# A change to a kernel

A Trainium2 kernel in raw Bass. Each change is traced through the code before it is run; then its result is given, and at the end why.

## The inputs

From the reference program:

~~~python
D_MODEL = 2048
BATCH = 1
SEQ = 256
DEPTH = 2
HEAD_DIM = 128
DN_HEADS = 6
DN_CONV = 4
DN_CHUNK = 64
POOL_WINDOWS = (2, 4, 8, 16)
POOL_GROUPS = 4
POOL_GROUP_DIM = 128
SWA_HEADS = 6
SWA_KV_HEADS = 2
SWA_WINDOW = 128
SWA_BLOCK = 128
ROPE_THETA = 10000.0
D_FF = 5632
FFN_CONV = 3
NORM_EPS = 1e-6
DN_W = DN_HEADS * HEAD_DIM
POOL_W = POOL_GROUPS * POOL_GROUP_DIM
SWA_W = SWA_HEADS * HEAD_DIM
SWA_KV_W = SWA_KV_HEADS * HEAD_DIM
MIX_W = DN_W + POOL_W + SWA_W
IN_SIZES = (3 * DN_W, DN_W, DN_HEADS, DN_HEADS, POOL_W, SWA_W, SWA_KV_W, SWA_KV_W)
IN_W = int(sum(IN_SIZES))
IN_OFFSETS = tuple(int(v) for v in np.cumsum(IN_SIZES)[:-1])
kernel_name = "hybrid_parallel_heads_deltanet_pool_swa"
_drawn_inputs = setup_inputs
def setup_inputs(seed: int = 0) -> dict:
    key = jax.random.key(seed)
    ks = jax.random.split(key, 24)
    f32 = jnp.float32
    def nrm(k, shape, scale):
        return jax.random.normal(k, shape, f32) * scale
    def gain(k, shape):
        return 1.0 + 0.02 * jax.random.normal(k, shape, f32)
    x = jax.random.normal(ks[0], (BATCH, SEQ, D_MODEL), f32)
    offs = jax.random.randint(ks[1], (BATCH, 1), 0, 1024)
    positions = (offs + jnp.arange(SEQ)[None, :]).astype(jnp.int32)
    dt = jnp.exp(jax.random.uniform(ks[2], (DEPTH, DN_HEADS), f32, math.log(1e-3), math.log(1e-1)))
    return {
        "x": x,
        "positions": positions,
        "norm_mix_pre": gain(ks[3], (DEPTH, D_MODEL)),
        "w_in": nrm(ks[4], (DEPTH, D_MODEL, IN_W), D_MODEL ** -0.5),
        "dn_conv_w": nrm(ks[5], (DEPTH, DN_CONV, 3 * DN_W), DN_CONV ** -0.5),
        "dn_a_log": jnp.log(jax.random.uniform(ks[6], (DEPTH, DN_HEADS), f32, 1.0, 16.0)),
        "dn_dt_bias": dt + jnp.log(-jnp.expm1(-dt)),
        "dn_norm_w": gain(ks[7], (DEPTH, HEAD_DIM)),
        "pool_w": nrm(ks[8], (DEPTH, POOL_GROUPS, POOL_GROUP_DIM, POOL_GROUP_DIM), POOL_GROUP_DIM ** -0.5),
        "pool_scale": gain(ks[9], (DEPTH, POOL_W)),
        "swa_sinks": nrm(ks[10], (DEPTH, SWA_HEADS), 1.0),
        "w_out": nrm(ks[11], (DEPTH, MIX_W, D_MODEL), MIX_W ** -0.5),
        "norm_mix_post": gain(ks[12], (DEPTH, D_MODEL)),
        "norm_ffn_pre": gain(ks[13], (DEPTH, D_MODEL)),
        "ffn_w_up": nrm(ks[14], (DEPTH, D_MODEL, 2 * D_FF), D_MODEL ** -0.5),
        "ffn_conv_w": nrm(ks[15], (DEPTH, FFN_CONV, 2 * D_FF), FFN_CONV ** -0.5),
        "ffn_conv_b": nrm(ks[16], (DEPTH, 2 * D_FF), 0.01),
        "ffn_w_down": nrm(ks[17], (DEPTH, D_FF, D_MODEL), D_FF ** -0.5),
        "norm_ffn_post": gain(ks[18], (DEPTH, D_MODEL)),
    }
def setup_inputs(seed=0):
    import zlib
    import numpy as np
    out = dict(_drawn_inputs(seed))
    spreads = {}
    factors = {'dn_norm_w': 3.948, 'pool_scale': 3.342, 'ffn_conv_b': 4.825, 'norm_ffn_post': 3.385}
    for name, (base, spread) in spreads.items():
        noise = np.random.default_rng([zlib.crc32(name.encode()), seed]).standard_normal(out[name].shape)
        drawn = base * np.exp(spread * noise) if base else spread * noise
        out[name] = jnp.asarray(drawn.astype(out[name].dtype))
    for name, factor in factors.items():
        out[name] = (out[name] * factor).astype(out[name].dtype)
    return out
~~~

## The kernel

This version passes the check below. Parts that the changes do not touch are left out, as marked.

~~~python
from contextlib import ExitStack
import concourse.bass as bass
import itertools
import numpy as np
from concourse import mybir
F32 = mybir.dt.float32
F32R = mybir.dt.float32r
I32 = mybir.dt.int32
ALU = mybir.AluOpType
ACT = mybir.ActivationFunctionType
AX = mybir.AxisListType
P = 128
D = 2048
T = 256
# ... lines 15 to 21 left out
CH = 64
# ... lines 23 to 62 left out
TURNED = tuple([(a, 0), (b, 0)] + [(bank, n) for bank in rest for n in range(2)]
# ... lines 64 to 76 left out
R_FB = R_FC + FFN_TAPS * 2 * FT
R_ALL = R_FB + 2 * FT
FROWS = R_ALL - R_ONE
C_ID, C_U, C_LS, C_BD = 0, P, 2 * P, 3 * P
C_SWA = 4 * P
C_COR = C_SWA + 3 * P
C_INVF = C_COR + NPOOL * 16
C_SGN = C_INVF + 1
C_ALL = C_SGN + 1
def constants():
    c = np.zeros((P, C_ALL), np.float32)
    i, j = np.arange(P)[:, None], np.arange(P)[None, :]
    same = (i // CH) == (j // CH)
    c[:, C_ID:C_ID + P] = i == j
    c[:, C_U:C_U + P] = same & (i <= j)
    c[:, C_LS:C_LS + P] = same & (i > j)
    c[:, C_BD:C_BD + P] = same
    far = np.float32(-1e30)
    c[:, C_SWA:C_SWA + P] = np.where(j <= i, 0, far)
    c[:, C_SWA + P:C_SWA + 2 * P] = np.where(j > i, 0, far)
    c[:, C_SWA + 2 * P:C_SWA + 3 * P] = np.where(j <= i, 0, far)
    for g, w in enumerate(WINDOWS):
        c[:, C_COR + 16 * g:C_COR + 16 * (g + 1)] = w / np.minimum(np.arange(16) + 1, w)
    freq = (1.0 / np.float32(10000.0) ** (np.arange(0, HD, 2, dtype=np.float32) / np.float32(HD))).astype(np.float32)
    c[:, C_INVF] = np.concatenate([freq, freq])
    c[:, C_SGN] = np.where(np.arange(P) < HD // 2, 1, -1)
    return c
def trunk(nc, a, out):
    with ExitStack() as ctx:
        def sb(name, shape, dt=F32):
            return ctx.enter_context(nc.sbuf_tensor(name, shape, dt))
        used = {}
        def sem(name):
            if name not in used:
                used[name] = ctx.enter_context(nc.semaphore(name))
            return used[name]
        x = sb("x", [P, TT, D])
        h_both = sb("h_both", [P, KT, 2, T], F32R)
        h_hi, h_lo = h_both[:, :, 0, :], h_both[:, :, 1, :]
        raw = sb("raw", [P, 2, 4096])
        w_hi = sb("w_hi", [P, 5, 1024], F32R)
        w_lo = sb("w_lo", [P, 5, 1024], F32R)
        gw = sb("gw", [P, GW_ALL])
        gw_hi = sb("gw_hi", [P, GW_ALL], F32R)
        gw_lo = sb("gw_lo", [P, GW_ALL], F32R)
        gate_rows = sb("gate_rows", [P, T])
        act_t = sb("act_t", [P, FT, T])
        scr = sb("scratch", [P, 18, 512])
        const = sb("const", [P, C_ALL])
        cos_t = sb("cos_t", [P, T])
        sin_t = sb("sin_t", [P, T])
        par_all = sb("par", [P, DEPTH, R_ALL])
        pool_w = sb("pool_w", [P, NPOOL, P])
        heads_all = sb("heads", [P, DEPTH, 3, DN_H])
        small = sb("small", [P, 64])
        gate = sb("gate", [P, 7, DN_H, TT])
        gate_g = sb("gate_g", [P, 7, 4])
        gtmp = sb("gtmp", [P, 4, DN_H, TT])
        ba = sb("ba", [P, TT, NBA])
        vec = sb("vec", [P, 11, 4])
        soft = sb("soft", [P, 4, REP, 2])
        mhalf = sb("mhalf", [P, 16])
        inv_rms = sb("inv_rms", [P, T])
        scaled = sb("scaled", [P, 2, 2, T])
        gate_half = scaled[:, 0, 0, :]
        ps = ctx.enter_context(nc.psum_tensor("ps", [P, 8, 512], F32))
        ident = const[:, C_ID:C_ID + P]
        upper = const[:, C_U:C_U + P]
        lower = const[:, C_LS:C_LS + P]
        block = const[:, C_BD:C_BD + P]
        inv_pair = inv_rms[:].unsqueeze(1).broadcast_to([P, 2, T])
        h_tok = scr[:, 0:8, :].rearrange("p a (b n) -> p (a b n)", b=1).rearrange("p (t d) -> p t d", t=TT)
        w_post = scr[:, 8:12, :]
        squares = scr[:, 12:16, :]
        y_ab = scr[:, 16:18, :].rearrange("p a (b n) -> p a b n", b=2)
        half = scr[:, 0:2, :].rearrange("p a (b n) -> p a b n", b=2)
        summed = scr[:, 2:4, :].rearrange("p a (b n) -> p a b n", b=2)
        (q_s, k_s, v_s, z_s, attn, _, _, kbeg, kdec, vb, pw, resid, u_m, e1, e2, vs, gb, eg_row) = (
            scr[:, i, :] for i in range(18))
        inv, o_m, low_m = v_s, e1, e1
        v_new, state = vs[:, 0:256], vs[:, 256:512]
        wq = scr[:, 5:7, :].rearrange("p a (m n) -> p (a m) n", m=2).rearrange("p m (c n) -> p m c n", c=4)
        w_of, qd_of = wq[:, :, 0:4:3, :], wq[:, :, 1:3, :]
        RESID_BANKS, STEP_BANKS = (3, 2), (6, 5)
        def chunk(ap, c):
            return mats(ap)[CH * c:CH * (c + 1), :, CH * c:CH * (c + 1)]
        def places(i, c):
            n = (5 - 2 * c) * CH
            flat_scr = scr[:, :, :].rearrange("p a n -> p (a n)")[:, i * 512 + CH * c:i * 512 + CH * c + 2 * n]
            return flat_scr.rearrange("p (h b n) -> p h b n", h=2, n=CH)[:, :, 0:3:2, :]
        def halves(ap):
            return ap.rearrange("p (m c n) -> p m c n", m=4, c=2)
        def state_bank(c):
            return 2 if c else 6
        rope_x, roped = scr[:, 0:2, :].rearrange("p a (b n) -> p (a b) n", n=T), scr[:, 2:4, :].rearrange("p a (b n) -> p (a b) n", n=T)
        v_tok = scr[:, 5, 0:T]
        prob, prob_t = scr[:, 6:9, 0:3 * P], scr[:, 9:12, 0:3 * P]
        rows1 = act_t[:, T_DN, :].rearrange("p (l n) -> p l n", l=DEPTH)
        rows2 = act_t[:, T_DN + 1:T_DN + 4, :].rearrange("p a n -> p (a n)").rearrange("p (l b n) -> p l b n", l=DEPTH, b=3)
        flat = act_t[:, T_QKV:T_Z, :].rearrange("p a n -> p (a n)")
        win = [flat[:, i * NPOOL * (T + 16):(i + 1) * NPOOL * (T + 16)].rearrange("p (g n) -> p g n", g=NPOOL)
               for i in range(2)]
        def mats(ap):
            return ap.rearrange("p (m n) -> p m n", m=4)
        def over(vec4):
            return vec4.unsqueeze(2).broadcast_to([P, 4, P])
        w_in = a["w_in"].rearrange("l (k p) n -> l p k n", p=P)
        w_up = a["ffn_w_up"].rearrange("l (k p) n -> l p k n", p=P)
        w_out = a["w_out"].rearrange("l (k p) n -> l p k n", p=P)
        w_down = a["ffn_w_down"].rearrange("l (k p) n -> l p k n", p=P)
        raw_a = raw[:, :, :].rearrange("p s (k n) -> p s k n", n=256)
        raw_b = raw[:, :, :].rearrange("p s (k n) -> p s k n", n=D)
        landed = [sem("landed0"), sem("landed1")]
        hi_done, lo_done, sub_used = sem("hi_done"), sem("lo_done"), sem("sub_used")
        def at(l):
            return slice(l, l + 1)
        def own(q, s):
            return 4 if s == 0 and q in (1, P_UP) else s
        def slot(l, q):
            return (l + q) % 2
        def landed_by(l, q, j=0):
            extra = 48 * min(max((q - P_OUT) // 2 + 1, 0), N_OUT // 2)
            return 16 * ((l * (PAIRS - 1) + q - 1) // 2 + 1) + 48 * (N_OUT // 2) * l + 16 * j + extra
        def out_sub(u):
            kind, xp = OUT_SUBS[u]
            return P_OUT + u // 4, u % 4, kind, xp
        def raw_part(l, q, s):
            n = s % 2 * 2 + s // 2 if q >= P_DOWN else s
            return raw[:, slot(l, q), n * 1024:(n + 1) * 1024]
        def hold(eng, s, value):
            eng.wait_ge(s, value)
            eng.sem_inc(sem("passed"), 1)
        blk = ctx.enter_context(nc.Block())
        def bank_of(f, t, c):
            return BANKS[f][t][c]
        def up_bank(ab, i):
            return 3 * (ab % 2) + (1 if ab % 2 else 2) * i
        GATE_BANK, RMS_BANK = 2, 6
        def wait_x(eng, l, f, t, c):
            if l > 0 or f > 0:
                eng.wait_ge(sem(f"x_new{t}"), 8 * l + 4 * f - 3 + c)
            else:
                eng.wait_ge(sem(f"x_in{t}{c}"), 16)
        def turned(f, k):
            b, n = TURNED[f][k]
            return ps[:, b, n * T:(n + 1) * T]
        def turned_count(l, f, k):
            return 9 * (2 * l + f) + (k + 1 if k < 2 else k // 2 + 2)
        def up_pair(ab, n):
            b, step = up_bank(ab, 0), 1 if ab % 2 else 2
            return ps[:, b:b + step + 1:step, n:n + T]
        A_PAIRS = N_IN + N_UP
        def sub_count(l, q, j=0):
            return l * SUBS + (8 if q == 1 else 12 if q == 0 else 8 * j + (4 * q + 8))
        def gates_act(act, l):
            act.wait_ge(sem("gate_x"), l + 1)
            act.activation(gtmp[:, 1], gtmp[:, 0], ACT.Abs).then_inc(sem("gate_abs"), 1)
            act.drain()
            act.activation(gtmp[:, 1], gtmp[:, 1], ACT.Exp, scale=-1.0)
            act.activation(gtmp[:, 2], ba[:, :, 0:DN_H].rearrange("p t h -> p h t"), ACT.Exp, scale=-1.0)
            act.activation(heads_all[:, l, 0, :], heads_all[:, l, 0, :], ACT.Exp)
            act.drain()
            act.activation(gtmp[:, 1], gtmp[:, 1], ACT.Ln, bias=1.0).then_inc(sem("gate_ln"), 1)
        def decays_act(act, l):
            act.wait_ge(sem("gate_sums"), l + 1)
            act.activation(gate[:, 3], gate[:, 1], ACT.Exp)
            act.activation(gate[:, 4], gtmp[:, 3], ACT.Exp)
# ... lines 244 to 281 left out
        def delta_act(act, l, g, more, begin, ahead, last=False):
# ... lines 283 to 286 left out
            for c in range(2):
                act.activation(halves(e1)[:, :, 1 - c, :], halves(q_s)[:, :, c, :],
# ... lines 289 to 302 left out
            for k in range(5):
                act.wait_ge(sem("residual"), 5 * v - 4 + k)
                for c in range(2):
                    act.activation(chunk(resid, c), chunk(ps[:, RESID_BANKS[c], :], c),
# ... lines 307 to 316 left out
            act.wait_ge(sem("attn_ready"), v)
# ... lines 318 to 322 left out
            for c in range(2):
                r = slice(CH * (1 - c), CH * (2 - c))
                act.activation(e2[r, :], ps[r, state_bank(c), :], ACT.Square).then_inc(sem("o_squared"), 1)
            for c in range(2):
                r = slice(CH * (1 - c), CH * (2 - c))
# ... lines 328 to 365 left out
        def swa_dve(dve, l, kv, more, finish, taps):
# ... lines 367 to 388 left out
            for b, sl in ((0, slice(0, P)), (1, slice(P, 3 * P))):
# ... lines 390 to 395 left out
            if kv + 1 < SWA_KV:
                rope_dve(dve, l, kv + 1)
            more(4, 5)
            taps(0)
            dve.wait_ge(sem("pv_done"), v)
            dve.tensor_copy(act_t[:, T_SQ + 3 * kv:T_SQ + 3 * kv + 2, :].rearrange("p a n -> p (a n)"), ps[:, 3, :])
            dve.tensor_copy(act_t[:, T_SQ + 3 * kv + 2, :], ps[:, 4, 0:T])
            dve.drain().then_inc(sem("swa_out"), 1)
            more(6, 7)
            finish(1)
        def delta_dve(dve, l, g, more, finish, taps, windowed=None, second=3):
            v = l * NG + g + 1
            last = windowed is not None
            dve.drain()
            dve.tensor_copy(gate_g[:], gate[:, :, bass.ds(2 * g, 2), :].rearrange("p v h t -> p v (h t)"))
            dve.drain()
            G, GC, BETA, EG, KD = (gate_g[:, i, :] for i in range(5))
            dve.tensor_copy(mats(gb), over(G)).then_inc(sem("g_spread"), 1)
            dve.wait_ge(sem("k_squared"), v)
            dve.tensor_reduce(vec[:, 1, :], mats(e2), AX.X, ALU.add)
            dve.tensor_tensor(vec[:, 6, :], BETA, EG, ALU.mult)
            dve.drain()
            dve.tensor_scalar(vec[:, 1, :], vec[:, 1, :], EPS, None, ALU.add)
            dve.drain().then_inc(sem("k_ms"), 1)
            more(0)
            dve.tensor_tensor(mats(kdec), mats(ps[:, 3, :]), over(KD), ALU.mult)
            dve.wait_ge(sem("k_rs"), v)
            dve.tensor_tensor(vec[:, 2, :], vec[:, 3, :], vec[:, 3, :], ALU.mult)
            dve.tensor_tensor(vec[:, 7, :], BETA, vec[:, 3, :], ALU.mult)
            dve.drain()
            dve.tensor_tensor(vec[:, 6, :], vec[:, 6, :], vec[:, 2, :], ALU.mult)
            dve.scalar_tensor_tensor(vec[:, 10, :], BETA, -1.0, vec[:, 2, :], ALU.mult, ALU.mult)
            dve.drain()
            dve.tensor_tensor(mats(kbeg), mats(ps[:, 3, :]), over(vec[:, 6, :]), ALU.mult)
            dve.wait_ge(sem("kv_turned"), 2 * v)
            dve.tensor_tensor(mats(vb), mats(ps[:, 4, :]), over(vec[:, 7, :]), ALU.mult)
            dve.drain().then_inc(sem("scaled"), 1)
            more(1)
            dve.wait_ge(sem("gc_rows"), v)
            dve.tensor_tensor(mats(gb), mats(ps[:, 2, :]), over(GC), ALU.subtract)
            dve.drain()
            dve.tensor_scalar(e1, gb, 0.0, None, ALU.max)
            dve.tensor_scalar(e2, gb, 0.0, None, ALU.min)
            dve.drain().then_inc(sem("decay_arg"), 1)
            dve.tensor_scalar(vec[:, 4, :], ps[:, 5, 0:4], -2.0 * EPS * HD, EPS * EPS * HD, ALU.mult, ALU.add)
            more(2)
            dve.wait_ge(sem("decayed"), v)
            for m in range(4):
                em = mats(e1)[:, m, :]
                dve.scalar_tensor_tensor(em, em, vec[:, 10, m:m + 1], lower, ALU.mult, ALU.mult)
            dve.drain()
            dve.wait_ge(sem("kk_done"), v)
            dve.tensor_tensor(pw, ps[:, 6, :], e1, ALU.mult).then_inc(sem("n_ready"), 1)
            dve.drain()
            dve.tensor_tensor(mats(low_m), ident.unsqueeze(1).broadcast_to([P, 4, P]), mats(pw), ALU.subtract)
            dve.wait_ge(sem("n_turned"), v)
            dve.tensor_tensor(mats(inv), mats(ps[:, 5, :]), ident.unsqueeze(1).broadcast_to([P, 4, P]),
                              ALU.add).then_inc(sem("inv_ready"), 2)
            more(3)
            finish(0)
            dve.tensor_tensor(mats(e2), mats(e2), upper.unsqueeze(1).broadcast_to([P, 4, P]), ALU.mult)
            dve.wait_ge(sem("eg_spread"), v)
            dve.tensor_tensor(qd_of, halves(q_s), halves(eg_row), ALU.mult)
            for k in range(5):
                more(4 + k)
                if 1 <= k < DN_TAPS:
                    taps(0, (k,))
                dve.wait_ge(sem("inv_product"), 5 * v - 4 + k)
                for c in range(2):
                    dve.scalar_tensor_tensor(chunk(inv, c), chunk(inv, c), 2.0, chunk(ps[:, STEP_BANKS[c], :], c),
                                             ALU.mult, ALU.subtract).then_inc(sem("inv_ready"), 1)
                dve.drain()
                if k == 0:
                    dve.drain()
                    dve.wait_ge(sem("qk_done"), v)
                    dve.tensor_tensor(attn, ps[:, 7, :], e2, ALU.mult).then_inc(sem("attn_ready"), 1)
                if k == second:
                    finish(1)
            more(9)
            taps(1)
            dve.memset(state, 0.0)
            more(10)
            dve.wait_ge(sem("w_done"), v)
            dve.tensor_copy(w_of, ps[:, 7, :].rearrange("p (m c n) -> p m c n", m=4, c=2))
            dve.drain().then_inc(sem("state_ready"), 2)
            finish(2)
            dve.wait_ge(sem("u_copied"), v)
            for n in range(4):
                t, c = n // 2, n % 2
                for h in range(2):
                    m, b = 2 * h + t, c ^ h
                    r = slice(CH * b, CH * (b + 1))
                    dve.wait_ge(sem("ws_done"), 8 * v - 7 + 2 * n + h)
                    dve.tensor_tensor(v_new[r, h * P:(h + 1) * P], mats(u_m)[r, m, :],
                                      mats(ps[r, state_bank(b), :])[:, m, :],
                                      ALU.subtract).then_inc(sem("v_new_ready"), 1)
                if last and n == 0:
                    more(11)
                if not last and n < 3:
                    taps(2, (1 + n,))
                if not last and n == 3:
                    more(11)
                if n < 3:
                    for h in range(2):
                        dve.wait_ge(sem("state_add"), 6 * v - 5 + 2 * n + h)
                        sh = state[:, h * P:(h + 1) * P]
                        dve.scalar_tensor_tensor(sh, sh, gate_g[:, 5 + (c ^ h), 2 * h + t:2 * h + t + 1],
                                                 ps[:, 3 + 4 * h, 0:P], ALU.mult,
                                                 ALU.add).then_inc(sem("state_ready"), 1)
                    dve.drain()
            if last:
                more(12)
                windowed()
            dve.wait_ge(sem("o_squared"), 2 * v)
            dve.tensor_reduce(vec[:, 8, :], mats(e2), AX.X, ALU.add)
            dve.drain()
            dve.scalar_tensor_tensor(vec[:, 8, :], vec[:, 8, :], 1.0 / HD, vec[:, 4, :], ALU.mult, ALU.add)
            dve.drain().then_inc(sem("o_ms"), 1)
            more(13 if last else 12)
            dve.wait_ge(sem("o_rs"), v)
            dve.wait_ge(sem("o_copied"), 2 * v)
            dve.tensor_tensor(mats(o_m), mats(o_m), over(vec[:, 9, :]), ALU.mult).then_inc(sem("o_ready"), 1)
            more(*((14, 15) if last else (13, 14, 15)))
            finish(3)
            dve.wait_ge(sem("o_turned"), v + 1)
            made = act_t[:, bass.ds(2 * g + T_DN, 2), :].rearrange("p a (t c n) -> p a t c n", t=2, c=2)
            o_of, z_of = (ap.rearrange("p (a t c n) -> p a t c n", a=2, t=2, c=2) for ap in (ps[:, 7, :], z_s))
            for c in range(2):
                dve.scalar_tensor_tensor(made[:, 0, :, c, :], o_of[:, 0, :, 1 - c, :], par_all[:, l, R_DNW:R_DNW + 1],
                                         z_of[:, 0, :, c, :], ALU.mult, ALU.mult)
            dve.scalar_tensor_tensor(made[:, 1], o_of[:, 1], par_all[:, l, R_DNW:R_DNW + 1], z_of[:, 1],
                                     ALU.mult, ALU.mult)
            dve.drain().then_inc(sem("delta_out"), 1)
        def gates_pe(pe, l):
            pe.wait_ge(sem("gate_g_ready"), l + 1)
            gm = gate[:, 0].rearrange("p h t -> p (h t)")
            chunk0, chunk1 = (block[:, CH * c:CH * c + 1].broadcast_to([P, P]) for c in range(2))
            for i, w in enumerate((upper, block, chunk0, chunk1)):
                ins = pe.matmul(ps[:, 7, 12 * i:12 * (i + 1)], w, gm, start=True, stop=True)
            ins.then_inc(sem("gate_summed"), 1)
        def swa_pe(pe, l, kv, more):
            v = l * SWA_KV + kv + 1
            pe.wait_ge(sem("swa_out"), v)
            pe.wait_ge(sem("evacuated"), l * A_PAIRS + 5)
            for t in range(TT):
                ins = pe.transpose(ps[:, 2, t * P:(t + 1) * P], act_t[:, T_SV + kv, t * P:(t + 1) * P], ident)
            ins.then_inc(sem("v_turned"), 1)
            pe.wait_ge(sem("roped"), v)
            for i in range(REP):
                pe.matmul(ps[:, 3 + i, 0:P], roped[:, i, 0:P], roped[:, 3, 0:P], start=True, stop=True)
                ins = pe.matmul(ps[:, 3 + i, P:3 * P], roped[:, i, P:T], roped[:, 3, :], start=True, stop=True)
            ins.then_inc(sem("scores_done"), 1)
            more(FILL_SWA["scores"])
            if kv == 0:
                hold(pe, sem("gate_exp"), l + 1)
            pe.wait_ge(sem("p_ready"), v)
            for i in range(REP):
                for b in range(3):
                    ins = pe.transpose(ps[:, 5 + i, b * P:(b + 1) * P], prob[:, i, b * P:(b + 1) * P], ident)
            ins.then_inc(sem("p_turned"), 1)
            more(FILL_SWA["turned"])
            pe.wait_ge(sem("v_tok_ready"), v)
            pe.wait_ge(sem("prob_t_ready"), v)
            for i in range(REP):
                bank, c = 3 + i // 2, (i % 2) * T
                pt = prob_t[:, i, :]
                pe.matmul(ps[:, bank, c:c + P], v_tok[:, 0:P], pt[:, 0:P], start=i != 1, stop=True,
                          skip_group_check=True)
                pe.matmul(ps[:, bank, c + P:c + T], v_tok[:, 0:P], pt[:, P:2 * P], start=False, stop=False,
                          skip_group_check=True)
                ins = pe.matmul(ps[:, bank, c + P:c + T], v_tok[:, P:T], pt[:, 2 * P:3 * P], start=False,
                                stop=True, skip_group_check=True)
            ins.then_inc(sem("pv_done"), 1)
            more(FILL_SWA["out"])
        def pool_pe(pe, l):
            pe.wait_ge(sem("pooled"), l + 1)
            pe.wait_ge(sem("pool_w_in"), 16 * (l + 1))
            for g in range(NPOOL):
                ins = pe.matmul(ps[:, 3 + 3 * (g // 2), (g % 2) * T:(g % 2 + 1) * T], pool_w[:, g, :],
                                win[(g + 1) % 2][:, g, 16:], start=True, stop=True)
            ins.then_inc(sem("pool_mixed"), 1)
        def delta_pe(pe, l, g, more, fill, tail=None, begin=False):
            def four(bank, w, r):
                w, r = mats(w), mats(r)
# ... lines 580 to 585 stand in the diff
                        ins = pe.matmul(chunk(ps[:, banks[c], :], c)[:, m, :], chunk(w, c)[:, m, :], chunk(r, c)[:, m, :],
                                        start=m == 0, stop=True, skip_group_check=True)
                return ins
            def turn(bank, src):
                for m in range(4):
                    ins = pe.transpose(ps[:, bank, m * P:(m + 1) * P], mats(src)[:, m, :], ident)
                return ins
            v = l * NG + g + 1
            def turn_kv(v):
                for i, src in enumerate((k_s, v_s)):
                    pe.wait_ge(sem("dn_silued"), 4 * v - 2 + i)
                    turn(3 + i, src).then_inc(sem("kv_turned"), 1)
            if begin:
                turn_kv(v)
                return
            more(fill["turned"])
            pe.wait_ge(sem("q_squared"), 2 * v)
            for m in range(4):
                pe.matmul(ps[:, 5, m:m + 1], mats(e1)[:, m, :], mhalf[:, 0:1], start=True, stop=True)
            pe.wait_ge(sem("g_spread"), v)
# ... lines 606 to 614 stand in the diff
            pe.wait_ge(sem("eg_spread"), v)
            turn(5, pw).then_inc(sem("n_turned"), 1)
            more(fill["n_turned"])
            for k in range(5):
                hold(pe, sem("inv_ready"), 12 * v - 10 + 2 * k)
                chunks(RESID_BANKS, inv, low_m).then_inc(sem("residual"), 1)
                more(fill["residual"][k])
                hold(pe, sem("resid_copied"), 10 * v - 8 + 2 * k)
                chunks(STEP_BANKS, resid, inv).then_inc(sem("inv_product"), 1)
# ... lines 624 to 630 stand in the diff
                    ins = pe.matmul(ps[r, 5, m * P:(m + 1) * P], chunk(inv, c)[:, m, :], vb[r, m * P:(m + 1) * P],
                                    start=m == 0, stop=True, skip_group_check=True)
            ins.then_inc(sem("uw_done"), 1)
            more(fill["uw"])
            for n in range(4):
                t, c = n // 2, n % 2
                def rows_of(h):
                    return slice(CH * (c ^ h), CH * ((c ^ h) + 1))
                for h in range(2):
                    m, b = 2 * h + t, c ^ h
                    pe.wait_ge(sem("state_ready"), 8 * v - 7 + 2 * n + h)
                    pe.matmul(ps[:, state_bank(b), m * P:(m + 1) * P],
                              wq[:, m, 2 * b:2 * b + 2, :].rearrange("p c n -> p (c n)"),
                              state[:, h * P:(h + 1) * P], start=True, stop=False,
                              skip_group_check=True).then_inc(sem("ws_done"), 1)
                more(fill["states"][n])
                hold(pe, sem("v_new_ready"), 8 * v - 7 + 2 * n + 1)
                if n < 3:
                    for h in range(2):
                        m = 2 * h + t
                        pe.matmul(ps[:, 3 + 4 * h, 0:P], kdec[rows_of(h), m * P:(m + 1) * P],
                                  v_new[rows_of(h), h * P:(h + 1) * P],
                                  start=True, stop=True).then_inc(sem("state_add"), 1)
                for h in range(2):
                    m, b = 2 * h + t, c ^ h
                    cols = slice(m * P + CH * b, m * P + CH * (b + 1))
                    ins = pe.matmul(ps[rows_of(1 - h), state_bank(b), m * P:(m + 1) * P], attn[rows_of(h), cols],
                                    v_new[rows_of(h), h * P:(h + 1) * P], start=False, stop=True,
                                    skip_group_check=True)
                if n == 3:
                    ins.then_inc(sem("o_done"), 1)
                if n < 3:
                    more(fill["steps"][n])
            more(fill["out"])
            pe.wait_ge(sem("o_copied"), 2 * v)
            if tail is None:
                turn_kv(v + 1)
            else:
                tail()
            pe.wait_ge(sem("o_ready"), v)
            turn(7, o_m).then_inc(sem("o_turned"), 1)
            more(fill["end"])
        def param_loads(l):
            dnc = a["dn_conv_w"].rearrange("l k (r c) -> l (k r) c", c=P)
            fc = a["ffn_conv_w"].rearrange("l k (r c) -> l (k r) c", c=P)
            fb = a["ffn_conv_b"].rearrange("l (r c) -> l r c", c=P)
            first = [(rows1[r:r + n, l, :], v[l]) for r, n, v in (
                (R_PRE, KT, a["norm_mix_pre"].rearrange("l (r c) -> l r c", c=P)),
                (R_FFN, KT, a["norm_ffn_pre"].rearrange("l (r c) -> l r c", c=P)),
                (R_DNC, DN_TAPS * DN_TILES, dnc),
                (R_PS, NPOOL, a["pool_scale"].rearrange("l (r c) -> l r c", c=P)),
                (R_DNW, 1, a["dn_norm_w"].rearrange("l (r c) -> l r c", c=P)))]
            rest = [(rows2[p0:p0 + r1 - r0, l, b, :], src[l, r0:r1, :])
                    for src, r0, r1, b, p0 in ((fc, 0, 128, 0, 0), (fc, 128, 256, 1, 0),
                                               (fc, 256, 264, 2, 0), (fb, 0, 88, 2, 8))]
            rest += [(heads_all[:, l, i, :], a[name][at(l), :].broadcast_to([P, DN_H]))
                     for i, name in enumerate(("dn_a_log", "dn_dt_bias", "swa_sinks"))]
            return first, rest
        @blk.sync
        def _(sp):
            def x_quarter(c):
                for t in range(TT):
                    sp.dma_start(x[:, t, 512 * c:512 * (c + 1)],
                                 a["x"][0, t * P:(t + 1) * P, 512 * c:512 * (c + 1)]).then_inc(sem(f"x_in{t}{c}"), 16)
            def first_pair(s):
                dst, src = raw_a[:, 1, 4 * s:4 * s + 4, :], w_in[0, :, 4 * s:4 * s + 4, HEAD[0][0]:HEAD[0][0] + 256]
                if s < 3:
                    sp.dma_start(dst, src).then_inc(sem(f"first_in{s}"), 16)
                else:
                    sp.dma_start(dst, src).then_inc(landed[1], 16)
            for s in range(4):
                x_quarter(s)
                first_pair(s)
            def pair(l, q, j, dst, src):
                sp.wait_ge(lo_done, l * SUBS + 8 * j + (4 * q if q < 3 else 4 * q + 4))
                sp.dma_start(dst, src).then_inc(landed[slot(l, q)], 16)
            def form_a(l, q, j, w, col):
                pair(l, q, j, raw_a[:, slot(l, q), :, :],
                     w[at(l), :, :, bass.ds(col, 256)].rearrange("l p k n -> (l p) k n"))
            def form_b(l, q, j, w, k):
# ... lines 711 to 808 left out
        def _(act):
# ... lines 810 to 840 left out
            def post_norm(l, f, hi_next):
                q_last = P_DOWN + N_DOWN - 1 if f else P_OUT + N_OUT - 1
                def square(t, c):
# ... lines 844 to 849 left out
                    bank = bank_of(f, t, c)
                    act.activation(squares[:, c, :], ps[:, bank, :], ACT.Square,
# ... lines 852 to 991 left out
        def _(dve):
# ... lines 993 to 1098 left out
            def x_lo(l, q, j, k, f, m):
                dve.wait_ge(sem("x_hi_done"), l * (N_OUT + N_DOWN) + f * N_OUT + 2 * j + (m + 1))
                sl = slice(2 * (q % 2), 2 * (q % 2) + 2)
                dve.tensor_tensor(h_lo[:, sl, :], act_t[:, bass.ds(k, 2), :], h_hi[:, sl, :].bitcast(F32),
                                  ALU.subtract).then_inc(sem("x_lo_done"), 1)
            def out_x_lo(l, xp):
                dve.wait_ge(sem("x_hi_done"), l * (N_OUT + N_DOWN) + xp + 1)
                sl = slice(2 * xp, 2 * xp + 2)
# ... lines 1107 to 1313 left out
        def _(pe):
            def three(dst, w, wl, xs, xl, start):
                pe.matmul(dst, w, xs, start=start, stop=False, skip_group_check=True)
                pe.matmul(dst, w, xl, start=False, stop=False, skip_group_check=True)
                return pe.matmul(dst, wl, xs, start=False, stop=True, skip_group_check=True)
# ... lines 1319 to 1327 left out
            def up_high(q, s, kk, i):
                k, c = 4 * s + kk, 256 * kk + 128 * i
                pe.matmul(ps[:, up_bank(q - P_UP, i), :], w_hi[:, own(q, s), c:c + P],
                          h_both[:, k, :, :].rearrange("p a n -> p (a n)"), start=k == 0, stop=False,
                          skip_group_check=True)
            def up_low(q, s, kk, i):
                k, c = 4 * s + kk, 256 * kk + 128 * i
                return pe.matmul(ps[:, up_bank(q - P_UP, i), 0:T], w_lo[:, own(q, s), c:c + P], h_hi[:, k, :],
                                 start=False, stop=True, skip_group_check=True)
# ... lines 1337 to 1426 left out
            def gate_pair(l):
# ... lines 1428 to 1430 left out
                for k in range(KT):
                    c = slice(NBA * k, NBA * k + P)
                    pe.matmul(ps[:, GATE_BANK, :], gw_hi[:, c], h_both[:, k, :, :].rearrange("p a n -> p (a n)"),
                              start=k == 0, stop=False, skip_group_check=True)
                    ins = pe.matmul(ps[:, GATE_BANK, 0:T], gw_lo[:, c], h_hi[:, k, :], start=False, stop=k == KT - 1,
                                    skip_group_check=True)
# ... lines 1437 to 1446 left out
            def pair_b(l, q, j, m, f, first):
                pe.wait_ge(sem("x_lo_done"), l * (N_OUT + N_DOWN) + f * N_OUT + 2 * j + (m + 1))
                for s in range(4):
# ... lines 1450 to 1453 left out
                    for t in range(TT):
                        tok = slice(t * P, (t + 1) * P)
# ... lines 1456 to 1460 left out
            def out_tile(l, u, t, k, c, at_c):
                _, s, kind, xp = out_sub(u)
                tok, cols = slice(t * P, (t + 1) * P), slice(512 * at_c, 512 * (at_c + 1))
                return three(ps[:, bank_of(0, t, c), :], h_hi[:, 2 * xp + k, tok], h_lo[:, 2 * xp + k, tok],
                             w_hi[:, s, cols], w_lo[:, s, cols], xp == 0 and k == 0)
# ... lines 1466 to 1506 left out
            def pair_b_last(l, q, j, m, f):
                pe.wait_ge(sem("x_lo_done"), l * (N_OUT + N_DOWN) + f * N_OUT + 2 * j + (m + 1))
                for t in range(TT):
                    tok = slice(t * P, (t + 1) * P)
                    for c in range(4):
                        for k in range(2):
                            s, at_c = 2 * (c // 2) + k, slice(512 * (c % 2), 512 * (c % 2 + 1))
# ... lines 1514 to 1541 left out
            for l in range(DEPTH):
# ... lines 1543 to 1553 left out
                def more_of(q, j, halves):
                    left = iter(range(2 * halves))
# ... lines 1556 to 1606 left out
~~~

## The check

Each version is built for the chip and then run in the instruction-level simulator with its race detector on. The run must end, and the outputs must be finite and agree with the reference within bounds. A version can fail by a data race, a semaphore race, a deadlock, NaN or inf, wrong values, a read of memory that it has not written, or a refusal by the build. The simulator fills memory that was never written with NaN and refuses most reads of bytes that still belong to an earlier tile.

## Change 1, to the kernel above

~~~diff
--- before.py
+++ after.py
@@ -580,6 +580,19 @@
                 for m in range(4):
                     ins = pe.matmul(ps[:, bank, m * P:(m + 1) * P], w[:, m, :], r[:, m, :], start=True, stop=True)
                 return ins
+            def diagonal(bank, w, r):
+                for m in range(4):
+                    for c in range(2):
+                        cols = slice(m * P + CH * c, m * P + CH * (c + 1))
+                        ins = pe.matmul(ps[CH * c:CH * (c + 1), bank, cols], w[:, cols], r[:, cols], start=m == 0,
+                                        stop=True, skip_group_check=True)
+                return ins
+            def by_chunk(bank, w, r):
+                for m in range(4):
+                    for c in range(2):
+                        ins = pe.matmul(halves(ps[:, bank, :])[:, m, c, :], mats(w)[CH * c:CH * (c + 1), m, :],
+                                        chunk(r, c)[:, m, :], start=m == 0 and c == 0, stop=True, skip_group_check=True)
+                return ins
             def chunks(banks, w, r):
                 for m in range(4):
                     for c in range(2):
@@ -606,9 +619,9 @@
             for m in range(4):
                 ins = pe.matmul(ps[:, 2, m * P:(m + 1) * P], mats(gb)[:, m, :], upper, start=True, stop=True)
             ins.then_inc(sem("gc_rows"), 1)
-            four(6, k_s, k_s).then_inc(sem("kk_done"), 1)
+            diagonal(6, k_s, k_s).then_inc(sem("kk_done"), 1)
             pe.wait_ge(sem("delta_out"), v)
-            four(7, k_s, q_s).then_inc(sem("qk_done"), 1)
+            diagonal(7, k_s, q_s).then_inc(sem("qk_done"), 1)
             more(fill["normed"])
             more(fill["products"])
             pe.wait_ge(sem("n_ready"), v)
@@ -624,7 +637,7 @@
                 more(fill["step"][k])
             pe.wait_ge(sem("inv_ready"), 12 * v)
             pe.wait_ge(sem("attn_ready"), v)
-            four(7, kbeg, inv).then_inc(sem("w_done"), 1)
+            by_chunk(7, kbeg, inv).then_inc(sem("w_done"), 1)
             for m in range(4):
                 for c in range(2):
                     r = slice(CH * c, CH * (c + 1))
~~~

### Trace

1. The hunks, in order.
- Hunk 1 adds `diagonal` (eight 64×64 matmuls into `ps[CH*c:CH*(c+1), bank, cols]`) and `by_chunk` (eight matmuls with K=64 into `halves(ps[:, bank, :])[:, m, c, :]`).
- Hunk 2 replaces `four` by `diagonal` for bank 6 (`kk_done`, k_s·k_s) and bank 7 (`qk_done`, k_s·q_s).
- Hunk 3 replaces `four(7, kbeg, inv)` by `by_chunk(7, kbeg, inv)` (`w_done`).
No semaphore, wait or buffer is added or removed.

2. `diagonal`, run by hand. `w[:, cols]` and `r[:, cols]` are [128, 64] fp32 SBUF slices starting at partition 0, so K=128, M=64, N=64.
- m=0, c=0: cols 0:64, output partitions 0:64, start true.
- m=0, c=1: cols 64:128, partitions 64:128, start true.
- m=2, c=1: cols 320:384, partitions 64:128, start false.
- m=3, c=1: cols 448:512, partitions 64:128, start false.
The output start partitions 0 and 64 are legal column tile positions. All eight use the same row position, so these are column tiles writing disjoint partitions of one bank. TensorE matmuls complete in program order, so the increment on the last one covers all eight.

3. Do the start flags give overwrites? The Trainium skill, "PSUM — Partial Sum Buffer", states that a first matmul clears the written-bits of the whole 2 KiB bank on the quadrants it writes and leaves the data in place. m=0, c=0 clears quadrants 0-1 and m=0, c=1 clears quadrants 2-3. Each later matmul writes columns not yet written in its quadrants, finds the bits clear and overwrites. The diagonal blocks hold the same values `four` gave them.

4. What stands in the off-diagonal blocks? Partitions 0:64 × columns m·128+64:m·128+128, and partitions 64:128 × columns m·128:m·128+64, are no longer written. The readers take the whole bank:
`dve.tensor_tensor(pw, ps[:, 6, :], e1, ALU.mult)` and `dve.tensor_tensor(attn, ps[:, 7, :], e2, ALU.mult)`.
e1 has been multiplied by `lower` = `same & (i > j)` and e2 by `upper` = `same & (i <= j)`, both zero off the diagonal blocks. Finite stale data times zero gives zero, but never-written bytes would be refused or give NaN. So each bank needs a full earlier writer.

5. Bank 6 on the first trip (l=0, g=0, v=1). `RMS_BANK` is 6, but its write lines are left out. `swa_pe` writes `ps[:, 5 + i, b*P:(b+1)*P]`, columns 0:384 only. `pool_pe` writes bank 3+3·(g//2), which is 6 for g=2,3, columns 0:256 and 256:512, on all partitions. `turned(f, k)` fills both halves of the banks in `TURNED`, and that list is only partly printed. Bank 7: `gates_pe` writes columns 0:48, `swa_pe` columns 0:384 for i=2, and `turn(7, o_m)` all 512 columns, but only at the end of a delta trip. The order of these phases against the first `delta_pe` lies in left-out lines. The printed lines therefore neither prove nor refute a never-written read at v=1. From v=2 on, bank 7 has been fully written by `by_chunk` and `turn(7, o_m)`, and bank 6 by the state matmuls `ps[:, state_bank(b), m*P:(m+1)*P]` for b=0. Those cover m=0 (n=0, h=0), m=2 (n=1, h=1), m=1 (n=2) and m=3 (n=3). The gap is confined to the first trip.

6. Is a stale read ordered against the old writer? That writer is TensorE, earlier in the same queue than the matmul carrying `kk_done` or `qk_done`. The DVE waits `kk_done >= v` and `qk_done >= v` before reading, so the order holds through those increments.

7. `by_chunk(7, kbeg, inv)`, run by hand. `halves(ps[:, 7, :])[:, m, c, :]` is partitions 0:128, columns m·128+64c to m·128+64c+64. The stationary operand `mats(kbeg)[64c:64c+64, m, :]` is [64, 128] and the moving operand `chunk(inv, c)[:, m, :]` is [64, 64], both starting at partition 64c.
- m=0, c=0: row tile 0, bank 7, columns 0:64, start true.
- m=0, c=1: row tile 64, bank 7, columns 64:128, start false.
- m=1, c=0: row tile 0, columns 128:192.
- m=3, c=1: row tile 64, columns 448:512.
The operands are legal. The first matmul clears all four quadrants, and all 512 columns are then overwritten once each, so `tensor_copy(w_of, ps[:, 7, :]...)` reads only fresh bytes.

8. Are the values equal? `four` summed over 128 rows of `inv`. `inv` is the transpose of `pw` plus identity, and later updates touch only `chunk(inv, c)`, so its off-diagonal blocks are zero where `pw` is. Summing over the 64 rows of chunk c gives the same sum.

9. Are the two row tiles kept apart in bank 7? Consecutive matmuls alternate between array rows 0:64 and 64:128, and each writes all four quadrants of bank 7. No wait stands between them. The Trainium skill, "TensorE: Matmul & The Clock Gate", states that matmuls on distinct row groups run concurrently, starting a few nanoseconds apart. The PSUM page states that two TensorE writes from different row tiles of one tiling mode into one bank × quadrant collide, and that software must synchronise them. Program order of start and end does not remove the overlap in time.

10. How do the neighbouring half-height matmuls avoid this? `chunks` writes `ps[:, banks[c], :]` with `RESID_BANKS, STEP_BANKS = (3, 2), (6, 5)`, one bank per row tile. The `state_add` matmuls use `ps[:, 3 + 4*h, 0:P]`, banks 3 and 7. The output matmuls use `state_bank(b)`, 6 or 2. The u matmuls into `ps[r, 5, ...]` share bank 5, but c=0 writes partitions 0:64 and c=1 partitions 64:128, which are different quadrants. `by_chunk` is the one printed place where both row tiles write the same bank and the same quadrants. The conflict arises at m=0, c=1 against m=0, c=0 in trip v=1, and repeats on every trip.

11. Other users of bank 7 around `by_chunk`: the DVE read into `attn` is closed by `pe.wait_ge(sem("attn_ready"), v)`, and the final `inv` by `inv_ready >= 12*v`. `w_done` still rises once per trip, as do `kk_done` and `qk_done`, so every wait value is unchanged and no deadlock or semaphore race follows.

12. Weighing. Earlier in time come the whole-bank reads of banks 6 and 7 at v=1. They fail only if no earlier phase filled those banks, which the printed lines leave open, so that fault is possible only. The row-tile collision in bank 7 follows from printed lines alone and occurs on every schedule and every trip. It ranks first. The forecast is a PSUM bank conflict in `by_chunk`, with a never-written read as the second candidate.

Verdict before the run: it fails with a data race (chance of passing: 17 in 100).

### Result

The version failed with a data race.

~~~text
PsumBankConflict: PSUM bank conflict (core 0): PE WRITE(ps) and the earlier PE WRITE(ps) both use PSUM bank 7, partitions 0-31, and nothing orders them: the earlier instruction is PE instruction #1425 and engine PE is only synchronized with PE instructions through #1400. PSUM collision: two Tensor Engine matmuls from different row tiles (stationary operands at SBUF partitions 0 and 64, tiling mode 64x128) write the same PSUM bank quadrant (partitions 0-127 and 0-127) without ordering. The PE array runs different row tiles of one tiling mode concurrently; on trn2 this is NRT error 1004 (PSUM_COLLISION) at 4 or more fp32 columns per matmul and silently wrong sums at 1-2 columns.
Prior Instruction I-6929 :  PE Matmult wait:S[attn_ready]>=R[PE_tmp_6546] out=[dt.float32@ps_set+3584:[[4096, 128], [1, 64]]] in=[dt.float32@scratch_set+1024:[[9216, 64], [1, 64]], dt.float32@scratch_set+3584:[[9216, 64], [1, 128]]] start_tensor_calc=True stop_tensor_calc=True tile_size=(64, 128) tile_position=(0, 0) 
Current Instruction I-6930 :  PE Matmult out=[dt.float32@ps_set+3648:[[4096, 128], [1, 64]]] in=[dt.float32@scratch_set+590912:[[9216, 64], [1, 64]], dt.float32@scratch_set+593408:[[9216, 64], [1, 128]]] start_tensor_calc=False stop_tensor_calc=True tile_size=(64, 128) tile_position=(64, 0) 
~~~

## Trying a fix

Steps 7, 9 and 10 found this fault: in `by_chunk`, I-6929 (`ps_set+3584`, columns 0:64, tile_position (0, 0)) and I-6930 (`ps_set+3648`, columns 64:128, tile_position (64, 0)) write all quadrants of bank 7 unordered. The repair must give each row tile its own bank, as `chunks` does.

~~~diff
--- before.py
+++ after.py
@@ -158,5 +158,5 @@
         wq = scr[:, 5:7, :].rearrange("p a (m n) -> p (a m) n", m=2).rearrange("p m (c n) -> p m c n", c=4)
         w_of, qd_of = wq[:, :, 0:4:3, :], wq[:, :, 1:3, :]
-        RESID_BANKS, STEP_BANKS = (3, 2), (6, 5)
+        RESID_BANKS, STEP_BANKS, W_BANKS = (3, 2), (6, 5), (6, 7)
         def chunk(ap, c):
             return mats(ap)[CH * c:CH * (c + 1), :, CH * c:CH * (c + 1)]
@@ -477,5 +477,6 @@
             more(10)
             dve.wait_ge(sem("w_done"), v)
-            dve.tensor_copy(w_of, ps[:, 7, :].rearrange("p (m c n) -> p m c n", m=4, c=2))
+            for c in range(2):
+                dve.tensor_copy(w_of[:, :, c, :], halves(ps[:, W_BANKS[c], :])[:, :, c, :])
             dve.drain().then_inc(sem("state_ready"), 2)
             finish(2)
@@ -588,9 +589,9 @@
                                         stop=True, skip_group_check=True)
                 return ins
-            def by_chunk(bank, w, r):
+            def by_chunk(banks, w, r):
                 for m in range(4):
                     for c in range(2):
-                        ins = pe.matmul(halves(ps[:, bank, :])[:, m, c, :], mats(w)[CH * c:CH * (c + 1), m, :],
-                                        chunk(r, c)[:, m, :], start=m == 0 and c == 0, stop=True, skip_group_check=True)
+                        ins = pe.matmul(halves(ps[:, banks[c], :])[:, m, c, :], mats(w)[CH * c:CH * (c + 1), m, :],
+                                        chunk(r, c)[:, m, :], start=m == 0, stop=True, skip_group_check=True)
                 return ins
             def chunks(banks, w, r):
@@ -638,5 +639,5 @@
             pe.wait_ge(sem("inv_ready"), 12 * v)
             pe.wait_ge(sem("attn_ready"), v)
-            by_chunk(7, kbeg, inv).then_inc(sem("w_done"), 1)
+            by_chunk(W_BANKS, kbeg, inv).then_inc(sem("w_done"), 1)
             for m in range(4):
                 for c in range(2):
~~~

Row tile 0 now writes only bank 6 and row tile 64 only bank 7. The wait `inv_ready >= 12*v` closes the last DVE read of bank 6, and `state_ready` holds the next state matmul until both copies have drained. No count changes. The risk is a left-out filler that uses bank 6 there. That seems less likely than a pass. Chance of passing: 82 in 100.

The patched version passed the check.

The run confirms that `W_BANKS` cures the collision in the simulator; the patched version was not run on a chip. "The repair must give each row tile its own bank" is too strong: a wait between the row tiles would also order them. The half-height matmuls of the change stay, and the only thing given up is the single copy into `w_of`, which is now two. That no filler uses bank 6 there rested on left-out lines, and the pass supports it.

## Why change 1 failed

The rule comes from the Trainium skill, "PSUM — Partial Sum Buffer": different row tiles of one tiling mode must not write one bank × quadrant unordered. Before the change `four` protected these lines, because its full-height operands formed a single row tile. A chip would be harmed: at 64 fp32 columns per matmul the skill page and the message both give error 1004 (not run on a chip).

The trace in hindsight. Step 9 decided it, with the pair named in step 10. Step 10 goes too far in calling `by_chunk` the one printed place where both row tiles write the same bank and quadrants: the `state_add` matmul of h=0 writes bank 3 from row tile 0 at n=0 and from row tile 64 at n=1, and that of h=1 writes bank 7 from row tile 64 and then from row tile 0. The waits on `state_ready` and `v_new_ready` between those steps order them, and `by_chunk` has no such wait. Step 5 says more of `turned(f, k)` than is printed: the `TURNED` line gives both halves to the banks in `rest`, while its printed part names only half 0 for `(a, 0)` and `(b, 0)`. Step 5 rested on left-out lines for the first writers of banks 6 and 7 and left that doubt open. The patched version leaves the `diagonal` calls as they were and passes, so the never-written read, ranked second in step 12, does not occur in the simulator.

To carry over. When a change splits a K=128 matmul into half-height matmuls whose operands start at partitions 0 and 64, list the bank and the output quadrants of each row tile. Row tiles of one tiling mode must not write one bank × quadrant unordered, even at disjoint columns: separate banks or quadrants, a wait or an explicit drain cures it.
